# A change to a kernel

A Trainium2 kernel in raw Bass. Each change is traced through the code before it is run; then its result is given, and at the end why.

## The inputs

From the reference program:

~~~python
D_MODEL = 1024
BATCH = 1
SEQ = 256
DEPTH = 2
CTX_LEN = 256
GRID_W = 64
HEAD_DIM = 64
MIX_W = D_MODEL
A_HEADS = D_MODEL // (4 * HEAD_DIM)
A_DK = HEAD_DIM // 2
A_DV = HEAD_DIM
A_W = A_HEADS * HEAD_DIM
B_HEADS = 3 * D_MODEL // (8 * HEAD_DIM)
B_KV_HEADS = 2
B_W = B_HEADS * HEAD_DIM
B_KV_W = B_KV_HEADS * HEAD_DIM
C_HEADS = 3 * D_MODEL // (8 * HEAD_DIM)
C_W = C_HEADS * HEAD_DIM
WIN_H = 8
WIN_W = 16
Q_BLOCK = 128
ROPE_THETA = 10000.0
EPS = 1e-6
SPLIT_SIZES = (A_W, A_W, A_W, A_W, B_W, B_KV_W, B_KV_W, B_W, C_W, C_W, C_W, C_W)
IN_W = sum(SPLIT_SIZES)
N_MIXERS = 2
RMS_EPS = 1e-6
LN_EPS = 1e-5
GMLP_EXPAND = 2
GMLP_WIDTH = GMLP_EXPAND * D_MODEL
GMLP_CHUNK = 128
GMLP_GROUPS = 8
GMLP_GROUP_WIDTH = GMLP_WIDTH // GMLP_GROUPS
HEADS_PER_GROUP = D_MODEL // HEAD_DIM
DILATED_GROUPS = ((128, 1), (512, 4), (2048, 16))
N_DIL_GROUPS = len(DILATED_GROUPS)
ATTN_WIDTH = HEADS_PER_GROUP * HEAD_DIM
ATTN_BLOCK = 128
N_A_LAYERS = (DEPTH + 1) // 2
def setup_inputs(seed=0):
    out = dict(first_inputs(seed))
    for name, value in second_inputs(seed + 1).items():
        if name != "x":
            out[name + "_2"] = value
    return out
def setup_inputs(seed=0):
    import zlib
    import numpy as np
    out = dict(_drawn_inputs(seed))
    spreads = {}
    factors = {'norm_g': 4.282,
     'b_ada': 4.317,
     'diff_q_norm': 8.0,
     'diff_k_norm': 8.0,
     'lambda_q1': 5.256,
     'lambda_k1': 7.892,
     'lambda_q2': 8.0,
     'lambda_k2': 8.0,
     'diff_subln': 6.096,
     'gqa_q_norm': 8.0,
     'gqa_k_norm': 8.0,
     'nat_q_norm': 8.0,
     'nat_k_norm': 8.0,
     'nat_rpb': 8.0,
     'a_ln_b_2': 30.265,
     'norm_post_2': 4.885,
     'a_ln_g_2': 8.0,
     'a_b_s_2': 4.253}
    for name, (base, spread) in spreads.items():
        noise = np.random.default_rng([zlib.crc32(name.encode()), seed]).standard_normal(out[name].shape)
        drawn = base * np.exp(spread * noise) if base else spread * noise
        out[name] = jnp.asarray(drawn.astype(out[name].dtype))
    for name, factor in factors.items():
        out[name] = (out[name] * factor).astype(out[name].dtype)
    return out
~~~

## The kernel

This version passes the check below. Parts that the changes do not touch are left out, as marked.

~~~python
import math
from contextlib import ExitStack
import numpy as np
import concourse.bass as bass
from concourse import mybir
F32 = mybir.dt.float32
F32R = mybir.dt.float32r
ALU = mybir.AluOpType
ACT = mybir.ActivationFunctionType
AX = mybir.AxisListType.X
P = 128
D = 1024
SEQ = 256
KT = D // P
NC = 512
HD = 64
# ... lines 17 to 20 left out
GRID_W, WIN_H, WIN_W = 64, 8, 16
# ... lines 22 to 25 left out
WORK_W = 20736
# ... lines 27 to 36 left out
PROJ = {
    "in0": (7, 8), "out0": (2, 8), "in1": (7, 8), "out1": (2, 8),
    "gin": (12, 8), "gout": (2, 16), "din": (20, 8), "dout": (2, 8),
# ... lines 40 to 42 left out
FOLLOWING = {"out0": "in1", "out1": "gin", "gout": "din", "dout": None}
BIAS_ROWS_AT = [(1, 1), (1, 2), (1, 3), (2, 0), (2, 1), (2, 2), (3, 0), (3, 1)]
BIAS_ROWS_AFTER = {1: ("in0", 0, 3), 2: ("in0", 0, 3), 3: ("in0", 1, 0), 4: ("in0", 1, 2), 5: ("in0", 2, 0), 6: ("in0", 2, 2), 7: ("in0", 2, 3)}
GATED_TURNS = {("gin", 10, 1): 0, ("gin", 11, 1): 1, ("gout", 0, 0): 2, ("gout", 0, 1): 3}
HALF_TURNED = {19: 0, 20: 1}
# ... lines 48 to 55 stand in the diff
    return c in (0, 2) and tt in X_TILES
def tiles_of(ph):
    return ALL_TILES if ph in ("in0", "out0", "in1") else X_TILES
def columns_of(ph, c, tt):
    return IN1_CTX[c] if ph == "in1" and tt in CTX_TILES else (0, NC)
def pieces_of(ph):
    return [(ph, c, pair) for c in range(PROJ[ph][0]) for pair in range(PROJ[ph][1] // 2)]
def ada_pieces(layer, chunks):
    return [(f"ada{layer}", j, pair) for j in chunks for pair in range(KT // 2)]
RAW = 3
SPLIT = 4
FIRST_ROWS = (0, 2, 1, 3)
ADA_BESIDE = dict(zip(pieces_of("in0")[4:], ada_pieces(0, (4, 5)) + ada_pieces(1, range(4))))
ADA_READY = {p: was[:2] for p, was in zip(pieces_of("in0")[5:], ADA_BESIDE.values()) if was[2] == 3}
GATE_ROW_AFTER = {9: 0, 10: 1, 12: 2}
def first_pieces():
    ahead = pieces_of("in0") + [None] * SPLIT
    order = ahead[:2 * SPLIT]
    for n, p in enumerate(pieces_of("in0")[SPLIT:], SPLIT):
        order += [ahead[n + SPLIT], ADA_BESIDE[p]]
    return [p for p in order if p]
PIECES = (first_pieces() + ada_pieces(1, (4, 5)) + pieces_of("out0") + pieces_of("in1")
          + pieces_of("out1") + pieces_of("gin") + pieces_of("gout") + pieces_of("din") + pieces_of("dout"))
# ... lines 79 to 84 stand in the diff
FIRST_BESIDE = {"in0": (2, 1), "in1": (2, 1), "din": (11, 1)}
CHUNK_HEADS = {
    0: [(0, 256, 32, "A", 0), (256, 256, 32, "A", 1)],
    2: [(0, 384, 64, "B", 0), (384, 128, 64, "B", 1)],
    4: [(0, 384, 64, "C", 0), (384, 128, 64, "C", 1)],
# ... lines 90 to 97 left out
def kept_columns(ph, c, tt, col, n):
    lo, w = columns_of(ph, c, tt)
    if ph == "in1" and tt in CTX_TILES:
        need = {0: (256, 512), 1: (0, 256), 2: (384, 512), 3: (0, 128), 4: (384, 512), 5: (0, 512), 6: (0, 128)}[c]
        lo, hi = need
    else:
        hi = lo + w
    a, b = max(lo, col), min(hi, col + n)
# ... lines 106 to 123 left out
def steps_beside(ph):
    c0, pair0 = FIRST_BESIDE[ph]
    slots = [p for p in pieces_of(ph) if (p[1], p[2]) >= (c0, pair0)]
    if ph == "din":
        slots = slots[::2][:DIL_HEADS - 1]
    return {(p, 1): i for i, p in enumerate(slots)}
def steps_at(ph):
    slots = steps_beside(ph)
    if ph in FIRST_SCORES:
        slots[(FIRST_SCORES[ph], 1)] = -1
    return slots
def fill_of(layer):
    first = len(steps_beside(f"in{layer}"))
    tasks = {}
    if layer == 0:
        tasks = {first + i + i // 4: [("products", p)] for i, p in enumerate(ada_pieces(1, (4, 5)))}
        for i, j in ((0, 3), (5, 4), (10, 5)):
            tasks.setdefault(first + i, []).append(("ada", "ada1", j))
    units = units_of(layer)
    first = 44 if layer == 0 else 23
    tts = ALL_TILES if layer == 0 else X_TILES
    for i, tt in enumerate(tts):
        tasks.setdefault(first + i, []).append(("y", tt, 0))
# ... lines 147 to 149 left out
    for i in range(SPLIT):
        tasks.setdefault(first + 1 + (2 if layer == 0 else 1) * i, []).append(("split", i))
    return tasks
def output_beside(layer):
    p = pieces_of(f"out{layer}")[:4]
# ... lines 155 to 161 left out
    def at(self, key):
        assert key not in self.found, (self.name, key)
        self.value += self.step
        self.found[key] = self.value
        return self.sem, self.step
# ... lines 167 to 170 left out
def first_then_second_block(nc, a, out, known):
    counts = {}
    with ExitStack() as ctx:
        def sb(name, shape, dt=F32):
            return ctx.enter_context(nc.sbuf_tensor(name, shape, dt))
# ... lines 176 to 178 left out
        banks = [ctx.enter_context(nc.psum_tensor(f"bank{i}", [P, 512], F32)) for i in range(8)]
        raw = sb("raw", [P, RAW, 2, NC])
        w_hi = sb("w_hi", [P, SPLIT, 2, NC], F32R)
        w_lo = sb("w_lo", [P, SPLIT, 2, NC], F32R)
# ... lines 183 to 188 stand in the diff
        gains = sb("gains", [P, 2, 384])
        base_tab = sb("base_tab", [P, 2, 3, 48])
        tabs = sb("tabs", [P, 2 * 2 * 2 * 96])
        win_mask = sb("win_mask", [P, GRID_W])
# ... lines 193 to 196 left out
        a_scale = sb("a_scale", [P, KT, 2])
        small = sb("small", [P, 252])
        def region(at, shape):
            n = int(np.prod(shape))
# ... lines 201 to 206 stand in the diff
        nat_bias = region(14336, (C_HEADS, 6, GRID_W))
        skewed = [work[0:BIAS_LINES, 14336 + SKEW_ROWS * BIAS_W * i:14336 + SKEW_ROWS * BIAS_W * (i + 1)] for i in range(2)]
        rpb_lines = work[0:BIAS_LINES, 14336 + 2 * SKEW_ROWS * BIAS_W:14336 + 2 * SKEW_ROWS * BIAS_W + RPB_W]
        ada_gate = region(16640, (3, D))
        ada_sums = region(19712, (2, NC))
        ada_first = region(0, (4, KT // 2, 2, NC))
        cpad = region(16384, (KT, 32))
        ada_rows = [region(16640 + NC * i, (NC,)) for i in range(2)]
# ... lines 215 to 259 left out
        landed = [sem(f"landed{i}", 16) for i in range(RAW)]
# ... lines 261 to 266 left out
        weights_hi, weights_lo, piece_used = sem("weights_hi"), sem("weights_lo"), sem("piece_used")
        ada_landed = {p: sem(f"ada_landed{i}", 16) for i, p in enumerate(ada_pieces(0, range(4)))}
# ... lines 269 to 290 left out
        def made_heads(u):
            if u[0] == "din":
# ... lines 293 to 353 left out
        def used_last(p):
            ph, c, pair = p
            if pair == PROJ[ph][1] // 2 - 1:
                return projected.seen((ph, c, tiles_of(ph)[-1]))
            return piece_used.seen(p)
# ... lines 359 to 362 left out
        def hT(part, ph, kt, tt):
            w = 512 if ph in ("in0", "out0", "in1") else SEQ
            kt = place_of(ph, kt)
            return part[:, kt * w + tt * P:kt * w + (tt + 1) * P]
# ... lines 367 to 421 left out
        def value_columns(kind, h):
            first, pair = {"A": (0, h // 2), "B": (256, 0), "C": (384, h // 2)}[kind]
# ... lines 424 to 433 left out
        def weight_source(p):
            ph, c, pair = p
# ... lines 436 to 443 left out
            elif ph == "gout":
                src, col = a["a_w_out_2"][0], c * NC
                pair = k_tile(ph, c, 2 * pair) // 2
# ... lines 447 to 452 left out
        def _(sp):
# ... lines 454 to 465 left out
            for n, p in enumerate(PIECES):
                if n >= RAW:
# ... lines 468 to 470 left out
                    else:
                        sp.wait_ge(*weights_hi.seen(was))
                        sp.wait_ge(*weights_lo.seen(was))
                sp.dma_start(raw[:, n % RAW, :, :], weight_source(p)).then_inc(*landed[n % RAW].at(p))
# ... lines 475 to 489 left out
            for tt in X_TILES:
                for c in range(2):
                    sp.wait_ge(*added.seen(("dout", c, tt)))
                    sp.dma_start(o[tt][:, c * NC:(c + 1) * NC], x[:, tt, c * NC:(c + 1) * NC]).then_inc(*stored.at((tt, c)))
            sp.wait_ge(*stored.seen((1, 1)))
        @block.tensor
        def _(pe):
            ring = [0]
            def ada_row(j):
                bank = take(pe, SCORE_BANKS[FIRST_ROWS.index(j) % 2], "ada_row", j)
                for p in ada_pieces(0, (j,)):
                    pe.wait_ge(*ada_landed[p].seen(p))
                    for k in range(2):
                        kt = 2 * p[2] + k
                        g = 32 * (kt % 4)
                        mm = pe.matmul(bank[g:g + 32, :], cpad[:, kt, :], ada_first[:, j, p[2], k, :], start=(kt < 4), stop=(kt >= 4))
                mm.then_inc(*ada_products_made.at(j))
            def ada_columns(j):
# ... lines 508 to 510 left out
                for i in range(4):
                    mm = pe.matmul(bank[:, 2 * i:2 * i + 2], ada_rows[at][:, i * P:(i + 1) * P], pick[:, :], start=(i == 0), stop=(i == 3))
                mm.then_inc(*ada_summed.at(("ada0", j)))
            def ada_total(name, j):
                if j < 4:
                    bank = take(pe, TURN_BANK, "ada", name, j)
                    pe.wait_ge(*ada_used((name, j, 3)))
                    for i in range(4):
                        for who in range(2):
                            mm = pe.matmul(bank[:, 2 * i + who:2 * i + who + 1], ada_sums[:, who, i * P:(i + 1) * P], ones[:, 0:1],
                                           start=(i == 0 and who == 0), stop=(i == 3 and who == 1))
                    mm.then_inc(*ada_summed.at((name, j)))
# ... lines 523 to 528 left out
            def norm_turns(ph, tt):
                turned.add((ph, tt))
                pe.wait_ge(*normed.seen((ph, tt)))
                for half in range(2):
                    bank = take(pe, 6 + half, "norm", ph, tt, half)
                    for i in range(4):
                        kt = half * 4 + i
                        mm = pe.transpose(bank[:, i * P:(i + 1) * P], xn[tt % 2][:, kt * P:(kt + 1) * P], ident[:, :])
                    mm.then_inc(*tpose.at((ph, tt, half)))
            def first_turn(tt, half):
                pe.wait_ge(*normed.seen(("in0", tt)))
                bank = take(pe, 6 + tt % 2, "norm", "in0", tt, half)
                for i in range(4):
                    kt = half * 4 + i
                    mm = pe.transpose(bank[:, i * P:(i + 1) * P], first_xn[tt][:, kt * P:(kt + 1) * P], ident[:, :])
                mm.then_inc(*tpose.at(("in0", tt, half)))
            def first_chunk(pieces):
                for half in range(2):
                    for tt in ALL_TILES:
# ... lines 548 to 550 left out
                        for p in pieces[2 * half:2 * half + 2]:
                            if tt == 0:
                                weights(p)
                            if p[2] % 2 and tt + 2 in ALL_TILES:
                                first_turn(tt + 2, half)
                            for k in range(2):
                                product("in0", 0, p, k, tt)
# ... lines 558 to 563 left out
            def y_turn(ph, src, tt, q):
                bank = take(pe, 6 + (tt if ph == "gout" else q) % 2, "y", ph, tt, q)
                for i in range(4):
                    kt = q * 4 + i
                    mm = pe.transpose(bank[:, i * P:(i + 1) * P], src[:, tt, kt * P:(kt + 1) * P], ident[:, :])
                mm.then_inc(*tpose.at((ph, tt, q)))
# ... lines 570 to 576 stand in the diff
                    ring[0] += 1
                if c == 0 and kt % 4 == 0:
                    pe.wait_ge(*h_hi_made.seen((ph, tt, kt // 4)))
                    pe.wait_ge(*h_lo_made.seen((ph, tt, kt // 4)))
                lo, w = columns_of(ph, c, tt)
# ... lines 582 to 590 stand in the diff
                    mm.then_inc(*piece_used.at(p))
            def weights(p):
                pe.wait_ge(*weights_hi.seen(p))
                pe.wait_ge(*weights_lo.seen(p))
            def head_turn(ph, c, tt):
# ... lines 596 to 601 left out
                for i in range(span[0] // P, (span[0] + span[1]) // P):
                    mm = pe.transpose(bank[:, i * P:(i + 1) * P], t[:, i * P:(i + 1) * P], ident[:, :])
                mm.then_inc(*tpose.at(("heads", ph, c, tt)))
            def project(ph, between=None, after_piece=None, chunk0=0):
                tts = tiles_of(ph)
                pairs = PROJ[ph][1] // 2
                for c in range(chunk0, PROJ[ph][0]):
                    pieces = [(ph, c, pair) for pair in range(pairs)]
# ... lines 610 to 615 stand in the diff
                            for p in pieces:
                                if p == pieces[-1] and normed_first and tt + 1 in tts and (ph, tt + 1) not in turned:
                                    norm_turns(ph, tt + 1)
                                if tt == tts[0]:
                                    weights(p)
                                for k in range(2):
                                    product(ph, c, p, k, tt)
# ... lines 623 to 629 stand in the diff
                        weights(p)
                        if len(tts) == 4 and n in (0, pairs - 1):
                            for tt in tts:
                                for k in range(2):
                                    product(ph, c, p, k, tt)
# ... lines 635 to 640 left out
                        if after_piece:
                            after_piece((p, 1))
                    for tt in tts if ending else ():
                        if tt == 3:
                            norm_turns(FOLLOWING[ph], 0)
# ... lines 646 to 652 stand in the diff
                    if between:
                        between(c)
            def by_half(ph, c, p, n, after_piece):
                tts = tiles_of(ph)
                for k in range(2):
                    for tt in tts:
                        product(ph, c, p, k, tt)
# ... lines 660 to 664 left out
            def output_products(layer, work):
                for tt, p in work:
                    if tt == 0:
                        weights(p)
                    for k in range(2):
                        product(f"out{layer}", 0, p, k, tt)
            def attention1(layer):
# ... lines 672 to 676 left out
                def score(u, i):
# ... lines 678 to 684 left out
                    for m in range(2 if kind == "A" else 1):
# ... lines 686 to 696 left out
                        mm = pe.matmul(bank[:, k0:512], qkT[base:base + d, tq, qt * P:(qt + 1) * P],
                                       qkT[base:base + d, tk, k0:512], start=True, stop=True)
                        mm.then_inc(*scores.at((u, m)))
                def turn(i):
# ... lines 701 to 704 left out
                    for j in range(kt0, 4):
                        mm = pe.transpose(bank[:, j * P:(j + 1) * P], probs[prob_slot(layer, u, 0)][:, j * P:(j + 1) * P], ident[:, :])
                    mm.then_inc(*probs_turned.at(u))
                def attend(i):
# ... lines 709 to 718 left out
                    for j in range(kt0, 4):
                        mm = pe.matmul(bank[:, 0:P], pT[i % 2][:, j * P:(j + 1) * P],
                                       vals[:, j, vcol:vcol + P], start=(j == kt0), stop=(j == 3))
                    mm.then_inc(*attended.at(u))
# ... lines 723 to 743 left out
            def attention2():
# ... lines 745 to 747 left out
                def score(*pair):
                    for i in pair:
                        qt, h = units[i]
                        if h in (0, DIL_HEADS // 2) and qt == 0:
                            for c in ([7, 6, 4, 3, 1, 0] if h == 0 else [18, 17, 15, 14, 12, 11]):
                                for tt in X_TILES:
                                    pe.wait_ge(*heads_turned.seen(("din", c, tt)))
# ... lines 755 to 758 left out
                    for g in range(DIL):
                        for i in pair:
# ... lines 761 to 764 left out
                            mm = pe.matmul(bank_of("dscore", i, second)[:, at:at + nk], dqkT[base:base + HD, g * 16 + h // 2, qt * P:(qt + 1) * P],
                                           dqkT[base:base + HD, g * 16 + 8 + h // 2, 0:nk], start=True, stop=True)
                            if g == DIL - 1:
                                mm.then_inc(*scores.at(("dil", i)))
                def turn(i, part):
                    n = DIL * (units[i][0] + 1)
                    lo = 4 * part
                    if lo < n:
                        pe.wait_ge(*exps.seen(("dil", i)))
                        bank = take(pe, TURN_BANK if i + 1 < solo or (i + part) % 2 else 0, "dpT", i, part)
                        for t in range(lo, min(lo + 4, n)):
                            mm = pe.transpose(bank[:, (t - lo) * P:(t - lo + 1) * P], probs2[i % 3][:, t * P:(t + 1) * P], ident[:, :])
                        mm.then_inc(*probs_turned.at(("dil", i, part)))
                def attend(i):
                    qt, h = units[i]
                    if h in (0, DIL_HEADS // 2) and qt == 0:
                        for c in ([8, 5, 2] if h == 0 else [19, 16, 13]):
                            for tt in X_TILES:
                                pe.wait_ge(*values_kept.seen(("din", c, tt)))
# ... lines 784 to 787 left out
                    for t in range(n):
                        g, kt = t // (qt + 1), t % (qt + 1)
                        mm = pe.matmul(bank[:, 0:P], pT2[i % 2][:, t * P:(t + 1) * P],
                                       dvals[:, kt, g, h // 2 * P:(h // 2 + 1) * P], start=(t == 0), stop=(t == n - 1))
                    mm.then_inc(*attended.at(("dil", i)))
                def step(i):
# ... lines 794 to 803 left out
                    if i in HALF_TURNED:
                        for j in (14, 15):
                            pe.wait_ge(*y_made.seen(("dil", j)))
                        y_turn("dout", dgate, HALF_TURNED[i], 0)
# ... lines 808 to 816 left out
            def dout_beside(i):
                if i < 0:
                    return
                pieces = pieces_of("dout")[:4]
                def products(tt, of):
                    for p in of:
                        if tt == 0:
                            weights(p)
                        for k in range(2):
                            product("dout", 0, p, k, tt)
                if i == 0:
                    products(0, pieces[:2])
                    return
                products(1, pieces[:1])
                for j in (30, 31):
                    pe.wait_ge(*y_made.seen(("dil", j)))
                for tt in X_TILES:
                    y_turn("dout", dgate, tt, 1)
                products(1, pieces[1:2])
                for tt in X_TILES:
                    products(tt, pieces[2:])
# ... lines 838 to 850 left out
            for layer in range(2):
# ... lines 852 to 855 left out
                for tt in tts[-2 if layer == 0 else -1:]:
                    output_products(layer, [(tt, p) for p in pieces_of(ph)[:4]])
# ... lines 858 to 860 left out
            def spatial_step(c):
                if c == 0:
                    pe.wait_ge(*setup_p.seen("ws"))
                    for half in range(2):
                        bank = take(pe, 6 + half, "ws", half)
                        for i in range(4):
                            mm = pe.transpose(bank[:, i * P:(i + 1) * P], ws_raw[:, half * 4 + i, :], ident[:, :])
                        mm.then_inc(*tpose.at(("ws", half)))
                if 6 <= c <= 9:
# ... lines 870 to 874 left out
                    for tt in X_TILES:
                        bank = take(pe, 6 + tt, "spatial", j, tt)
                        for i in range(2):
                            g = 2 * j + i
                            mm = pe.matmul(bank[:, i * 256:(i + 1) * 256], ws_T[:, g, :], gv[:, tt, g * 256:(g + 1) * 256],
                                           start=True, stop=True)
                        mm.then_inc(*spatial.at((j, tt)))
            def gated_turns(place):
                if place[1] and place[0] in GATED_TURNS:
                    q = GATED_TURNS[place[0]]
                    for tt in X_TILES:
                        pe.wait_ge(*gated.seen(("z", q, tt)))
                        y_turn("gout", gu, tt, q)
            project("gin", spatial_step, gated_turns)
            project("gout", None, gated_turns)
            project_with("din", attention2(), dout_beside)
            project("dout", chunk0=1)
        @block.scalar
        def _(act):
            at = [0]
            def split_until(n):
# ... lines 896 to 904 stand in the diff
                act.activation(junk, x[:, tt, half * NC:(half + 1) * NC], ACT.Square, accum_out=sm(SS + 2 * tt + half)) \
                    .then_inc(*squares.at((ph, tt, half)))
                act.wait_ge(*squares.seen((ph, tt, half)))
            def norm_tile(ph, tt):
                bias = ph in ("in0", "in1")
                v = vt[tt % 2]
                act.wait_ge(*tpose.seen((ph, tt, 1)))
                if tt >= 2:
                    act.wait_ge(*h_lo_made.seen((ph, tt - 2, 1)))
                if bias and tt == 0:
                    act.wait_ge(*ada_scale_made.seen((ph, 1)))
                for i in range(4):
                    kt = 4 + i
                    who = 0 if tt in X_TILES else 1
                    ins = act.activation(v[:, kt * P:(kt + 1) * P], bank_of("norm", ph, tt, 1)[:, i * P:(i + 1) * P],
                                         ACT.Identity, scale=norm_scale(ph, kt, who),
                                         bias=ada_cols[:, kt, who:who + 1] if bias else 0.0)
                ins.then_inc(*scaled_a.at((ph, tt)))
                act.wait_ge(*scaled_v.seen((ph, tt)))
                for half in range(2):
                    if half == 1:
                        act.wait_ge(*scaled_a.seen((ph, tt)))
                    act.activation(hT4(h_hi, ph, half * 4, tt), v[:, half * 512:(half + 1) * 512].rearrange("p (k t) -> p k t", k=4),
# ... lines 928 to 942 stand in the diff
                for tt in tiles_of(following)[1:]:
                    norm_tile(following, tt)
            def y_part(ph, tt, q):
                act.wait_ge(*tpose.seen((ph, tt, q)))
                act.activation(hT4(h_hi, ph, q * 4, tt), bank_of("y", ph, tt, q)[:, :].rearrange("p (k t) -> p k t", k=4),
                               ACT.Copy).then_inc(*h_hi_made.at((ph, tt, q)))
            def process_in(ph, c, beside, turned):
                for tt in tiles_of(ph):
# ... lines 951 to 957 left out
                    if c in CHUNK_VALUES:
                        col, n, place = CHUNK_VALUES[c]
                        steps.append((vals[:, tt, place:place + n], bank[:, col:col + n], ACT.Copy))
# ... lines 961 to 964 left out
                    if span:
# ... lines 966 to 969 left out
                        if c == 2 and a_ == 0:
                            a_ = 384
                            steps.append((heads[tt][:, 0:a_].rearrange("p (i k d) -> p k i d", k=B_KV, d=HD),
                                          bank[:, 0:a_].rearrange("p (k i d) -> p k i d", k=B_KV, d=HD), ACT.Copy))
                        steps.append((heads[tt][:, a_:b_], bank[:, a_:b_], ACT.Copy))
                    for out_ap, in_ap, f in steps:
                        last = act.activation(out_ap, in_ap, f)
                    last.then_inc(*values_kept.at(u))
# ... lines 978 to 980 left out
            def square_heads(ph, c, k):
                if ph == "din" or c < 0 or k >= len(tiles_of(ph)):
# ... lines 983 to 992 left out
            def turned_heads(ph, c, tt):
# ... lines 994 to 998 left out
                if ph == "din":
# ... lines 1000 to 1005 left out
                if ph != "din" and not roped(c, tt):
# ... lines 1007 to 1017 left out
                act.activation(dst[:, tile0 + t0:tile0 + t0 + n, tt * P:(tt + 1) * P],
                               bank_of("heads", ph, c, tt)[:, t0 * P:(t0 + n) * P].rearrange("p (k t) -> p k t", k=n),
                               ACT.Copy).then_inc(*heads_turned.at((ph, c, tt)))
            def project(ph, process, after_piece=None, turns=None):
                pairs = PROJ[ph][1] // 2
                tts = tiles_of(ph)
                limit = SPLIT_AT[(ph, 0, 0)] + PROJ[ph][0] * pairs if ph == "in0" else len(SPLITS)
# ... lines 1025 to 1031 stand in the diff
                            turned_heads(ph, *at[0])
                        if after_piece:
                            after_piece((p, 0))
                        if ph in ("in0", "in1"):
                            square_heads(ph, c - 1, n + 2)
                        if turns:
                            turns(p)
                        if n < pairs - 1:
                            split_until(min(limit, SPLIT_AT[p] + SPLIT + 1))
                        if n < pairs - 1 and at[1] and at[1][1] in tts:
                            turned_heads(ph, *at[1])
                        if n < pairs - 1 or not after_piece:
                            if n == pairs - 1:
                                split_until(min(limit, SPLIT_AT[p] + SPLIT + (1 if ph in FOLLOWING else 0)))
                                process(ph, c)
                                split_until(min(limit, SPLIT_AT[p] + SPLIT + 1))
                        else:
                            process(ph, c, lambda: after_piece((p, 1)),
                                    lambda: turned_heads(ph, *at[1]) if at[1] and at[1][1] in tts else None)
                            split_until(min(limit, SPLIT_AT[p] + SPLIT + 1))
                            continue
                        if after_piece:
                            after_piece((p, 1))
            def attention1(layer):
# ... lines 1056 to 1079 left out
                def keep_turned(i):
# ... lines 1081 to 1085 left out
                    act.activation(pT[i % 2][:, k0:512], bank_of("pT", u)[:, k0:512], ACT.Copy).then_inc(*pT_a.at(u))
# ... lines 1087 to 1096 left out
                def step(i):
# ... lines 1098 to 1103 left out
                    for task in fill.get(i, ()):
                        if task[0] == "y":
                            y_part(f"out{layer}", *task[1:])
                        if task[0] == "split":
                            split_until(SPLIT_AT[(f"out{layer}", 0, 0)] + task[1] + 1)
# ... lines 1109 to 1126 left out
            def first_h_hi(tt, half):
                act.wait_ge(*first_scaled(tt, half))
                act.activation(hT4(h_hi, "in0", half * 4, tt), first_vt[half][tt % 2].rearrange("p (k t) -> p k t", k=4),
                               ACT.Copy).then_inc(*h_hi_made.at(("in0", tt, half)))
# ... lines 1131 to 1154 left out
            for layer in range(2):
                ph = f"out{layer}"
                y_part(ph, tiles_of(ph)[-1], 1)
                following = FOLLOWING[ph]
# ... lines 1159 to 1169 left out
            def process_gin(ph, c):
                if c == 1:
                    for half in range(2):
                        act.wait_ge(*tpose.seen(("ws", half)))
                        act.activation(ws_T[:, half * 4:half * 4 + 4, :], bank_of("ws", half)[:, :].rearrange("p (g t) -> p g t", g=4),
                                       ACT.Copy).then_inc(*setup_a.at("ws_turned" + str(half)))
                for tt in X_TILES:
# ... lines 1177 to 1179 left out
                    if c < 4:
                        act.activation(gv[:, tt, c * NC:(c + 1) * NC], bank[:, :], ACT.Gelu).then_inc(*values_kept.at(u))
                    elif c < 8:
                        act.activation(gu[:, tt, (c - 4) * NC:(c - 3) * NC], bank[:, :], ACT.Gelu).then_inc(*values_kept.at(u))
# ... lines 1184 to 1207 left out
            def squares_after_post(tt):
                for half in range(2):
                    act.wait_ge(*added.seen(("gout", half, tt)))
                    square("din", tt, half)
            project("gout", process_post, None, gated_turns)
            end_of("gout", lambda tt: post_tile("gout", 1, tt), squares_after_post)
            def process_din(ph, c, beside, turned):
                col = DIN_COLS[c]
                for tt in X_TILES:
# ... lines 1217 to 1223 left out
                    if col >= 18:
                        act.activation(dgate[:, tt, (col - 18) * NC:(col - 17) * NC], src, ACT.Silu).then_inc(*values_kept.at(u))
# ... lines 1226 to 1233 left out
            def dil_keep(i):
                qt = dil_unit(i)[0]
                for part in range(qt + 1):
# ... lines 1237 to 1239 left out
                    lo, n = (512, 256) if part else (0, 512 if qt else 384)
                    act.activation(pT2[i % 2][:, lo:lo + n], bank_of("dpT", i, part)[:, 0:n], ACT.Copy).then_inc(*pT_a.at(("dil", i, part)))
# ... lines 1242 to 1256 left out
        def _(pool):
# ... lines 1258 to 1389 left out
            norm("gin")
            pool.wait_ge(*out_scaled.seen(("out1", 1, 1)))
# ... lines 1392 to 1406 left out
            def post(ph):
                for tt in X_TILES:
                    if ph == "gout" and tt:
                        norm("din", (0,))
# ... lines 1411 to 1415 left out
            post("gout")
            norm("din", (1,))
            pool.wait_ge(*added.seen(("gout", 1, 1)))
            pool.dma_start(post_gain, a["norm_post_2"][1:2, :].broadcast_to([P, D])).then_inc(*start_loads["post"].at(1))
            for c in range(20):
                for tt in X_TILES:
                    u = ("din", c, tt)
# ... lines 1423 to 1426 left out
            post("dout")
        @block.vector
        def _(dve):
            at = [0]
            def split_until(n):
# ... lines 1432 to 1439 stand in the diff
                slot = PIECE_AT[p] % RAW
                dve.wait_ge(*landed[slot].seen(p))
                if pair == 0:
                    before = {("ada0", 4): None, ("ada0", 5): ("ada0", 4, 1), ("ada1", 0): ("ada0", 5, 1), ("ada1", 5): ("ada1", 4, 0)}.get((name, j), (name, j - 1))
                    if before:
                        dve.wait_ge(*ada_summed.seen(before))
                for k in range(2):
                    for who in ada_whos(name, j):
                        to, w, c = ada_sums[:, who, :], raw[:, slot, k, :], cvec[:, 2 * pair + k, who:who + 1]
                        if pair == 0 and k == 0:
                            dve.tensor_scalar(to, w, c, None, ALU.mult).then_inc(*ada_vector.at((*p, k, who)))
                            continue
                        dve.wait_ge(*ada_vector.seen((*p, 0, who) if k else (name, j, pair - 1, 1, who)))
                        dve.scalar_tensor_tensor(to, w, c, to, ALU.mult, ALU.add).then_inc(*ada_vector.at((*p, k, who)))
            def ada_keep(name, j):
# ... lines 1455 to 1466 left out
                if j >= 4:
                    dve.wait_ge(*start_loads["gate_bias"].seen(2))
                    for who in ada_whos(name, j):
                        to = ada_gate[:, 2 * layer + who, (j - 4) * NC:(j - 3) * NC]
                        dve.wait_ge(*ada_summed.seen((name, j, who)))
                        dve.tensor_tensor(to, to, bank_of("ada", name, j, who)[:, :], ALU.add).then_inc(*ada_kept.at((name, j, who)))
            def normalise(ph, tt):
                dve.wait_ge(*rstd.seen((ph, tt)))
                if tt >= 2 and ph != "in0":
                    dve.wait_ge(*tpose.seen((ph, tt - 2, 1)))
                dve.tensor_scalar(first_xn[tt] if ph == "in0" else xn[tt % 2], x[:, tt, :], sm(RS + tt), None, ALU.mult).then_inc(*normed.at((ph, tt)))
            def norm_tile(ph, tt):
                bias = ph in ("in0", "in1")
                v = vt[tt % 2]
                who = 0 if tt in X_TILES else 1
                dve.wait_ge(*tpose.seen((ph, tt, 0)))
                if bias and tt == 0:
                    dve.wait_ge(*ada_scale_made.seen((ph, 0)))
                for i in range(4):
                    src, dst = bank_of("norm", ph, tt, 0)[:, i * P:(i + 1) * P], v[:, i * P:(i + 1) * P]
                    if bias:
                        ins = dve.tensor_scalar(dst, src, norm_scale(ph, i, who), ada_cols[:, i, who:who + 1], ALU.mult, ALU.add)
                    else:
                        ins = dve.tensor_scalar(dst, src, norm_scale(ph, i, who), None, ALU.mult)
                ins.then_inc(*scaled_v.at((ph, tt)))
                if tt + 2 in tiles_of(ph):
                    normalise(ph, tt + 2)
                for half in range(2):
                    dve.wait_ge(*h_hi_made.seen((ph, tt, half)))
                    hi = hT4(h_hi, ph, half * 4, tt).bitcast(F32)
                    dve.tensor_tensor(hT4(h_lo, ph, half * 4, tt), v[:, half * 512:(half + 1) * 512].rearrange("p (k t) -> p k t", k=4),
                                      hi, ALU.subtract).then_inc(*h_lo_made.at((ph, tt, half)))
# ... lines 1499 to 1519 stand in the diff
                dve.wait_ge(*h_hi_made.seen((ph, tt, q)))
                src = bank_of("y", ph, tt, q)[:, :].rearrange("p (k t) -> p k t", k=4)
                dve.tensor_tensor(hT4(h_lo, ph, q * 4, tt), src, hT4(h_hi, ph, q * 4, tt).bitcast(F32), ALU.subtract) \
                    .then_inc(*h_lo_made.at((ph, tt, q)))
            def project(ph, process, after_piece=None):
                pairs = PROJ[ph][1] // 2
                limit = SPLIT_AT[(ph, 0, 0)] + PROJ[ph][0] * pairs if ph == "in0" else len(SPLITS)
# ... lines 1527 to 1533 stand in the diff
                        first_block = ph in ("in0", "in1")
                        if first_block:
                            process(ph, c - 1, (n + 2,), ("sum",) if n < pairs - 1 else ("sum", "finish"))
                        if p in ADA_READY:
# ... lines 1538 to 1540 left out
                        if first_block and c != 1 and n < pairs - 1:
                            process(ph, c - 1, (n + 2,), ("finish",))
                        if n < pairs - 1:
                            split_until(min(limit, SPLIT_AT[p] + SPLIT + 1))
                        if first_block and c == 1 and n < pairs - 1:
# ... lines 1546 to 1548 left out
                        if n == pairs - 1:
                            split_until(min(limit, SPLIT_AT[p] + SPLIT + (1 if ph in FOLLOWING else 0)))
                            process(ph, c)
                            split_until(min(limit, SPLIT_AT[p] + SPLIT + 1))
            def process_in(ph, c, stages=(0, 1), parts=("sum", "finish")):
# ... lines 1554 to 1557 left out
                def sum_squares(tt):
                    u = (ph, c, tt)
                    lo, w = head_span(*u)
                    dve.wait_ge(*head_sq.seen(u))
                    dve.tensor_reduce(ss_of(tt % 2, w // d), sq[:, lo:lo + w].rearrange("p (n d) -> p n d", d=d), AX, ALU.add) \
                        .then_inc(*head_sum.at(u))
                def scale(tt):
                    u = (ph, c, tt)
                    lo, w = head_span(*u)
                    t = heads[tt][:, lo:lo + w].rearrange("p (n d) -> p n d", d=d)
# ... lines 1568 to 1570 left out
                def finish(tt):
                    u = (ph, c, tt)
                    lo, w = head_span(*u)
# ... lines 1574 to 1578 left out
                    for col, w_, _, name, q in CHUNK_HEADS[c]:
                        k = kept_columns(ph, c, tt, col, w_)
                        if not k:
                            continue
# ... lines 1583 to 1587 left out
                    t = heads[tt][:, lo:lo + w]
                    ins = dve.tensor_tensor(t, t, swapped[0][:, lo:lo + w], ALU.add)
# ... lines 1590 to 1598 left out
            def out_tile(ph, c, tt):
                u = (ph, c, tt)
                who = 2 if ph == "out1" else 0 if tt in X_TILES else 1
                dve.wait_ge(*projected.seen(u))
                dve.tensor_tensor(out_part[tt % 2], bank_of("proj", *u)[:, :], ada_gate[:, who, c * NC:(c + 1) * NC], ALU.mult) \
                    .then_inc(*out_scaled.at(u))
                dve.wait_ge(*out_scaled.seen(u))
                dve.tensor_tensor(x[:, tt, c * NC:(c + 1) * NC], x[:, tt, c * NC:(c + 1) * NC], out_part[tt % 2], ALU.add) \
# ... lines 1607 to 1712 left out
            def first_h_lo(tt, half):
                dve.wait_ge(*h_hi_made.seen(("in0", tt, half)))
                hi = hT4(h_hi, "in0", half * 4, tt).bitcast(F32)
                dve.tensor_tensor(hT4(h_lo, "in0", half * 4, tt), first_vt[half][tt % 2].rearrange("p (k t) -> p k t", k=4),
                                  hi, ALU.subtract).then_inc(*h_lo_made.at(("in0", tt, half)))
# ... lines 1718 to 1771 left out
            for layer in range(2):
                lam_init = 0.8 - 0.6 * math.exp(-0.3 * layer)
                e1, e2 = sm(LAM_EXP + 2 * layer), sm(LAM_EXP + 2 * layer + 1)
                dve.tensor_tensor(sm(NLAM + layer), e2, e1, ALU.subtract).then_inc(*setup_v.at(("lam", layer)))
# ... lines 1776 to 1780 left out
            end_of("out0", out_tile)
# ... lines 1782 to 1784 left out
            end_of("out1", out_tile)
            def process_gin(ph, c):
                if c < 4:
                    for tt in X_TILES:
                        dve.wait_ge(*values_kept.seen((ph, c, tt)))
                        dve.bn_stats(sm(STATS + 24 * tt + 6 * c, 6), gv[:, tt, c * NC:(c + 1) * NC]).then_inc(*stats.at((c, tt)))
# ... lines 1791 to 1826 left out
            def post_tile(ph, c, tt):
                if c == 0:
                    return
                dve.wait_ge(*start_loads["post"].seen(0 if ph == "gout" else 1))
# ... lines 1831 to 1839 left out
            end_of("gout", post_tile)
            dve.wait_ge(*start_loads["dil_tab"].seen(0))
            dve.wait_ge(*start_loads["dil_mask"].seen(0))
            def process_din(ph, c):
                for tt in X_TILES:
# ... lines 1845 to 1859 left out
                    rope_product(dve, swapped[tt], bank, 0, 512, NC, HD, tabs[:, t + HD:t + 2 * HD]).then_inc(*dil_rope.at(u))
# ... lines 1861 to 1891 left out
                    dve.scalar_tensor_tensor(g, bank_of("dout", j)[:, h % 2 * HD:(h % 2 + 1) * HD], sm(DRZ + j % 4), g, ALU.mult, ALU.mult) \
# ... lines 1893 to 1900 left out
                post_tile("dout", 1, tt)
# ... lines 1902 to 1906 left out
def _constants():
# ... lines 1908 to 1925 left out
    first = np.clip(q - WIN_W // 2, 0, GRID_W - WIN_W)
# ... lines 1927 to 1945 left out
~~~

## The check

Each version is built for the chip and then run in the instruction-level simulator with its race detector on. The run must end, and the outputs must be finite and agree with the reference within bounds. A version can fail by a data race, a semaphore race, a deadlock, NaN or inf, wrong values, a read of memory that it has not written, or a refusal by the build. The simulator fills memory that was never written with NaN and refuses most reads of bytes that still belong to an earlier tile.

## Change 1, to the kernel above

~~~diff
--- before.py
+++ after.py
@@ -48,8 +48,12 @@
 FIRST_TURNED = {(1, 2, 1): 0, (1, 3, 0): 1, (1, 3, 1): 2, (2, 0, 0): 3}
 TURNED_AFTER = {(2, 0): 0, (2, 1): 1, (3, 0): 2, (3, 1): 3}
 def turned_at(ph, c, n, k):
-    if ph == "din" or c > 2:
-        return (c - 1, TURNED_AFTER[(n, k)]) if c and (n, k) in TURNED_AFTER else None
+    if ph == "din":
+        if c == 2 and n == 0:
+            return 0, k
+        return (c - 1, TURNED_AFTER[(n, k)]) if c > 1 and (n, k) in TURNED_AFTER else None
+    if c > 2:
+        return (c - 1, TURNED_AFTER[(n, k)]) if (n, k) in TURNED_AFTER else None
     tt = FIRST_TURNED.get((c, n, k))
     return None if tt is None else (0, tt)
 def roped(c, tt):
@@ -79,6 +83,17 @@
 PIECE_AT = {p: n for n, p in enumerate(PIECES)}
 SPLITS = [p for p in PIECES if not p[0].startswith("ada")]
 SPLIT_AT = {p: n for n, p in enumerate(SPLITS)}
+EXTRA_BLOCKS = {
+    ("gin", 0, 0): (4096, 5120, 6144, 7168, 14336, 15360, 16640, 17664),
+    ("gout", 1, 4): (0, 1024, 2048, 3072, 16384, 17408, 18432, 19456),
+    ("din", 0, 0): tuple(range(4096, 12288, 1024)),
+}
+EXTRA = {(ph, c, pair + i): at[2 * i:2 * i + 2] for (ph, c, pair), at in EXTRA_BLOCKS.items() for i in range(4)}
+RING = [p for p in SPLITS if p not in EXTRA]
+RING_AT = {p: n for n, p in enumerate(RING)}
+WIDE = ("gin", "din")
+SECOND_TURNED = {"gin": ("gin", 1, 0), "din": ("din", 1, 1)}
+ENDING = {"out0": 4, "out1": 4, "gout": 8, "dout": 4}
 BESIDE = ("in0", "in1", "din")
 SCORE_BANKS, TURN_BANK, OUT_BANK = (4, 5), 6, 7
 FIRST_SCORES = {"in0": ("in0", 2, 0), "in1": ("in1", 2, 0)}
@@ -183,6 +198,8 @@
         x = sb("x", [P, 4, D])
         h_hi = sb("h_hi", [P, 4096], F32R)
         h_lo = sb("h_lo", [P, 4096], F32R)
+        with nc.sbuf_tensor("work_r", [P, WORK_W], F32R) as work_r:
+            pass
         work = sb("work", [P, WORK_W])
         stage = sb("stage", [P, STAGE_W])
         ident = sb("ident", [P, P])
@@ -201,6 +218,11 @@
             v = work[:, at:at + n]
             names = " ".join("abcd"[:len(shape)])
             return v.rearrange(f"p ({names}) -> p {names}", **{k: s for k, s in zip("abcd", shape)}) if len(shape) > 1 else v
+        def w_slot(p):
+            if p in EXTRA:
+                return tuple(work_r[:, at:at + 2 * NC].rearrange("p (k n) -> p k n", k=2) for at in EXTRA[p])
+            s = RING_AT[p] % SPLIT
+            return w_hi[:, s, :, :], w_lo[:, s, :, :]
         qkT = region(0, (14, 512))
         vals = region(7168, (4, V_W))
         gate = region(10240, (4, D))
@@ -570,7 +592,7 @@
             def product(ph, c, p, k, tt):
                 kts = PROJ[ph][1]
                 kt = p[2] * 2 + k
-                s = SPLIT_AT[p] % SPLIT
+                high, low = w_slot(p)
                 if kt == 0:
                     n = 4 if ph in BESIDE else 6
                     take(pe, ring[0] % n, "proj", ph, c, tt)
@@ -582,9 +604,9 @@
                 bank = bank_of("proj", ph, c, tt)[:, lo:lo + w]
                 first, last = kt == 0, kt == kts - 1
                 at = k_tile(ph, c, kt)
-                pe.matmul(bank, hT(h_hi, ph, at, tt), w_lo[:, s, k, lo:lo + w], start=first, stop=False)
-                pe.matmul(bank, hT(h_lo, ph, at, tt), w_hi[:, s, k, lo:lo + w], start=False, stop=False)
-                mm = pe.matmul(bank, hT(h_hi, ph, at, tt), w_hi[:, s, k, lo:lo + w], start=False, stop=last)
+                pe.matmul(bank, hT(h_hi, ph, at, tt), low[:, k, lo:lo + w], start=first, stop=False)
+                pe.matmul(bank, hT(h_lo, ph, at, tt), high[:, k, lo:lo + w], start=False, stop=False)
+                mm = pe.matmul(bank, hT(h_hi, ph, at, tt), high[:, k, lo:lo + w], start=False, stop=last)
                 if last:
                     mm.then_inc(*projected.at((ph, c, tt)))
                 elif k == 1 and tt == tiles_of(ph)[-1]:
@@ -610,6 +632,19 @@
                     if c == 0 and ph == "in0":
                         first_chunk(pieces)
                         continue
+                    if ph in WIDE and c == 0:
+                        for tt in tts:
+                            for p in pieces_of(ph)[:8]:
+                                if tt == 0:
+                                    if p == SECOND_TURNED[ph]:
+                                        norm_turns(ph, 1)
+                                    weights(p)
+                                for k in range(2):
+                                    product(ph, p[1], p, k, tt)
+                    if ph in WIDE and c < 2:
+                        if between:
+                            between(c)
+                        continue
                     if c == 0 and pairs <= SPLIT:
                         normed_first = ph in ("in1", "gin", "din")
                         for tt in tts:
@@ -623,7 +658,7 @@
                         if between:
                             between(c)
                         continue
-                    ending = pieces[-SPLIT:] if ph in FOLLOWING and c == PROJ[ph][0] - 1 else []
+                    ending = pieces[-ENDING[ph]:] if ph in FOLLOWING and c == PROJ[ph][0] - 1 else []
                     for n, p in enumerate(pieces):
                         if p in ending:
                             continue
@@ -646,7 +681,7 @@
                         for p in ending:
                             if tt == tts[0]:
                                 weights(p)
-                            if tt == tts[-1] and p == ending[-1] and FOLLOWING[ph]:
+                            if tt == tts[-1] and p == ending[5 if ph == "gout" else 3] and FOLLOWING[ph]:
                                 norm_turns(FOLLOWING[ph], 1 if tt == 3 else 0)
                             for k in range(2):
                                 product(ph, c, p, k, tt)
@@ -896,9 +931,9 @@
                 for i in range(at[0], min(n, len(SPLITS))):
                     p = SPLITS[i]
                     act.wait_ge(*landed[PIECE_AT[p] % RAW].seen(p))
-                    if i >= SPLIT:
-                        act.wait_ge(*used_last(SPLITS[i - SPLIT]))
-                    act.activation(w_hi[:, i % SPLIT, :, :], raw[:, PIECE_AT[p] % RAW, :, :], ACT.Copy) \
+                    if p in RING_AT and RING_AT[p] >= SPLIT:
+                        act.wait_ge(*used_last(RING[RING_AT[p] - SPLIT]))
+                    act.activation(w_slot(p)[0], raw[:, PIECE_AT[p] % RAW, :, :], ACT.Copy) \
                         .then_inc(*weights_hi.at(p))
                 at[0] = max(at[0], n)
             def square(ph, tt, half):
@@ -928,15 +963,26 @@
                                    ACT.Copy).then_inc(*h_hi_made.at((ph, tt, half)))
             def end_of(ph, process_tile, squares_of):
                 following, tts = FOLLOWING[ph], tiles_of(ph)
+                first = SPLIT_AT[(following, 0, 0)]
+                if len(tts) == 2:
+                    process_tile(0)
+                    if ph == "gout":
+                        split_until(first + 2)
+                    squares_of(0)
+                    split_until(first + (2 if ph == "out1" else 5))
+                    norm_tile(following, 0)
+                    split_until(first + (4 if ph == "out1" else 6))
+                    process_tile(1)
+                    split_until(first + (4 if ph == "out1" else 7))
+                    squares_of(1)
+                    split_until(first + 8)
+                    norm_tile(following, 1)
+                    return
                 for tt in tts[:-1]:
                     process_tile(tt)
                     squares_of(tt)
-                first = SPLIT_AT[(following, 0, 0)]
-                if len(tts) == 4:
-                    norm_tile(following, 0)
+                norm_tile(following, 0)
                 split_until(first + SPLIT - 1)
-                if len(tts) == 2:
-                    norm_tile(following, 0)
                 process_tile(tts[-1])
                 squares_of(tts[-1])
                 split_until(first + SPLIT)
@@ -1025,7 +1071,7 @@
                 for c in range(PROJ[ph][0] - (1 if FOLLOWING.get(ph) and pairs <= SPLIT else 0)):
                     for n in range(pairs):
                         p = (ph, c, n)
-                        if ph in FOLLOWING and c == PROJ[ph][0] - 1 and n >= pairs - SPLIT:
+                        if ph in FOLLOWING and c == PROJ[ph][0] - 1 and n >= pairs - ENDING[ph]:
                             continue
                         at = [turned_at(ph, c, n, k) for k in range(2)]
                         if at[0] and at[0][1] in tts:
@@ -1432,8 +1478,8 @@
                 for i in range(at[0], min(n, len(SPLITS))):
                     p = SPLITS[i]
                     dve.wait_ge(*weights_hi.seen(p))
-                    dve.tensor_tensor(w_lo[:, i % SPLIT, :, :], raw[:, PIECE_AT[p] % RAW, :, :],
-                                      w_hi[:, i % SPLIT, :, :].bitcast(F32), ALU.subtract).then_inc(*weights_lo.at(p))
+                    high, low = w_slot(p)
+                    dve.tensor_tensor(low, raw[:, PIECE_AT[p] % RAW, :, :], high.bitcast(F32), ALU.subtract).then_inc(*weights_lo.at(p))
                 at[0] = max(at[0], n)
             def ada_products(p):
                 name, j, pair = p
@@ -1499,21 +1545,27 @@
             def end_of(ph, process_tile):
                 following, tts = FOLLOWING[ph], tiles_of(ph)
                 first = SPLIT_AT[(following, 0, 0)]
+                if len(tts) == 2:
+                    process_tile(ph, 1, 0)
+                    split_until(first + (1 if ph == "out1" else 2))
+                    normalise(following, 0)
+                    split_until(first + (2 if ph == "out1" else 3))
+                    norm_tile(following, 0)
+                    split_until(first + (2 if ph == "out1" else 6))
+                    process_tile(ph, 1, 1)
+                    split_until(first + (4 if ph == "out1" else 7))
+                    normalise(following, 1)
+                    split_until(first + 8)
+                    norm_tile(following, 1)
+                    return
                 for tt in tts[:-1]:
                     process_tile(ph, 1, tt)
                     if tt:
                         normalise(following, tt - 1)
-                if len(tts) == 2:
-                    normalise(following, 0)
-                if len(tts) == 4:
-                    norm_tile(following, 0)
+                norm_tile(following, 0)
                 split_until(first + SPLIT - 1)
-                if len(tts) == 2:
-                    norm_tile(following, 0)
                 process_tile(ph, 1, tts[-1])
                 split_until(first + SPLIT)
-                if len(tts) == 2:
-                    normalise(following, 1)
                 for tt in tiles_of(following)[1:]:
                     norm_tile(following, tt)
             def y_part(ph, tt, q):
@@ -1527,7 +1579,7 @@
                 for c in range(PROJ[ph][0] - (1 if FOLLOWING.get(ph) and pairs <= SPLIT else 0)):
                     for n in range(pairs):
                         p = (ph, c, n)
-                        if ph in FOLLOWING and c == PROJ[ph][0] - 1 and n >= pairs - SPLIT:
+                        if ph in FOLLOWING and c == PROJ[ph][0] - 1 and n >= pairs - ENDING[ph]:
                             continue
                         if after_piece:
                             after_piece((p, 0))
~~~

### Trace

1. Hunks in order.
 - `turned_at`: din chunk 0 turns at (c=2, n=0, k). Chunk c-1 turns at the old places only for c > 1.
 - `EXTRA_BLOCKS`, `EXTRA`, `RING`, `RING_AT`, `WIDE`, `SECOND_TURNED`, `ENDING`: 12 pieces get private hi/lo slots of 1024 words in `work`. The others keep the ring of 4.
 - `work_r`: opened and closed before `work`, same width, F32R.
 - `w_slot`: gives (high, low) per piece.
 - `product`: reads `w_slot(p)`.
 - PE `project`: gin/din chunks 0 and 1 run together, tt outermost. `ending` takes `ENDING[ph]` pieces (8 for gout). The following norm turn is at `ending[5]` or `ending[3]`.
 - ACT `split_until`: writes `w_slot(p)[0]`, with a ring wait only for RING pieces.
 - ACT `end_of`: new order for two tiles.
 - ACT `project`: skips n >= pairs - ENDING.
 - DVE `split_until`, `end_of`, `project`: the same.

2. Do slot indices and extents hold? `at[2*i:2*i+2]` for i = 0..3 uses eight offsets per block, and each block has eight. gin,0,0 gets 4096/5120, and gin,0,3 gets 16640/17664, ending at 18688. gout,1,7 gets 18432/19456, ending at 20480, below 20736. din,0,3 gets 10240/11264, ending at 12288. `rearrange("p (k n) -> p k n", k=2)` on 1024 words gives [P, 2, 512], the shape of a raw slot. The extents close.

3. Is `work_r` the memory of `work`? It is freed at the end of its `with`, and `work` of the same byte size is allocated next, so it takes the freed place. The F32R writes then go through an F32R tensor, as `w_hi` does. DVE reads `high.bitcast(F32)` as before.

4. Is gin's block clear of live data during the end of out1? 4096..7168 is `qkT`, 7168..8192 is `vals`, 14336..16384 is `nat_bias`, and 16640..18688 is `ada_gate` rows 0 and 1. out1 uses `who = 2`, which is 18688..19712, so it is untouched. ACT splits gin's block only in `end_of("out1")`, after `y_part(ph, tiles_of(ph)[-1], 1)`, which waits on a PE transpose. MATMULs complete in program order (the Trainium skill's TensorE page), so the earlier score and attend reads have ended. DVE's low writes follow `weights_hi`. This closes.

5. Ring waits around gin. RING omits (gin,0,0..3), so (gin,1,0) follows out1's last pieces, and its predecessor four back is (out1,1,0). `used_last` gives `piece_used` there and `projected` for pair 3. In the end of out1 PE runs tt outermost and completes these without needing gin weights. (gin,2,0) is ring-preceded by (gin,1,0), whose `piece_used` comes when tt = 1 is finished. That is consistent.

6. PE gin start: tt 0, (gin,0,0..3), then `norm_turns(ph, 1)` before `weights((gin,1,0))`. DVE in `end_of("out1")` reaches first+4, then `normalise(following, 1)`, then first+8. ACT has `squares_of(1)` after first+4, then first+8. The first four pieces are available without the turn, and the turn without the later four. This closes.

7. gout is the phase with eight pairs and `ENDING` = 8. Number its pieces 0..15: (0,0..7) are 0..7 and (1,0..7) are 8..15. PE at c = 1: `ending = pieces[-8:]` is all eight, so the n loop continues past every one. The final loop is tt outer, and for tt = 0 it calls `weights(p)` for all of 8..15 before `projected(("gout",1,0))`. So pieces 12..15, which are the EXTRA ones (1,4..7), must be split before tile 0 can finish.

8. Which ACT call splits 12..15? In `project("gout", process_post, None, gated_turns)`, `after_piece` is None. At c=0, n=0 the call is `split_until(0+4+1)`, covering 0..4. At n=3 it is 8, covering 0..7. At n=6 it is 11, covering 0..10. At n=7 both calls give 7+4+1 = 12, covering 0..11; gout is in FOLLOWING, so the first already has the +1. At c=1, `range(PROJ[ph][0] - ...)` subtracts 0 because 8 > SPLIT, so the loop runs, but `n >= pairs - ENDING[ph]` is n >= 0 and every n meets `continue`. ACT leaves `project` with `at[0]` = 12, where gout piece 12 is unsplit. Before the change n = 0..3 of c = 1 ran and reached 8+3+5 = 16, which was exactly enough.

9. Does `end_of` make up for it? The next ACT statement is `end_of("gout", lambda tt: post_tile("gout", 1, tt), squares_after_post)`. With two tiles its first action is `process_tile(0)`, and only then comes `split_until(first + 2)`, which would sweep 12..15. The body of ACT's `post_tile` is left out. Its work is on the result of (gout,1,0), which does not exist before `projected(("gout",1,0))`.

10. Could DVE break the circle? DVE `project` has the same split calls for gout: it reaches 12 at (0,7) and skips all of c = 1. Its `end_of` starts with `process_tile(ph, 1, 0)`, the `post_tile` whose c = 1 path handles the last chunk of tile 0, before `split_until(first + 2)`. `weights_lo` for 12..15 comes only from DVE's split. Even if ACT did get ahead to `squares_after_post(0)`, that waits `added.seen(("gout", half, 0))` for both halves, which needs the finished chunk. DVE would still need to pass tile 0's post step before writing `low`.

11. The cycle: PE waits in `weights(("gout",1,4))` on `weights_hi` and `weights_lo`. DVE waits for gout chunk 1 tile 0 before it splits piece 12. ACT has the same order. SP stalls too: `raw` slots refill only after `weights_hi` and `weights_lo`. No other engine increments these semaphores. This is certain on every schedule, unless a left-out line of `post_tile` or `process_post` splits; nothing needed one there before.

12. din, briefly. Banks 0..3 take (0,tt0), (1,tt0), (0,tt1), (1,tt1), and chunk 0's heads now turn in c = 2. Whether the heads buffer is doubled for din is in left-out lines, so this stays open. `dqkT` writes follow the PE turns, which come after the EXTRA reads. The hang comes earlier than any of this.

13. Slots and aliasing hold. The fault met first is gout's last chunk, where pieces (1,4..7) are never split before both splitting engines turn to a tile that needs them. No data race precedes it in the printed lines. The forecast is a deadlock, with some doubt left for the unseen post-step lines.

Verdict before the run: it deadlocks (chance of passing: 10 in 100).

### Result

The version deadlocked.

~~~text
DeadlockException: Deadlock detected!
simulate(): machine quiescent with 29 timeline(s) still parked — deadlock:
  core 0 I-10627: parked on SemWait { wait: SyncWait { sync_type: semaphore, id: 167, ant_name: Some("values_kept"), wait_mode: sem_ge_imm, wait_value: Some(83), wait_reg: None }, receive_overhead_ns: 35 }
  core 0 I-12765: parked on SemWait { wait: SyncWait { sync_type: semaphore, id: 151, ant_name: Some("rstd"), wait_mode: sem_ge_imm, wait_value: Some(23), wait_reg: None }, receive_overhead_ns: 7 }
[cut]
~~~

## Trying a fix

Step 11 found this circle. `values_kept` at 83 likely counts tile 0 of gout chunk 1 (56 + 24 + 2 before it), and `rstd` at 23 its post norm; the other parked lines are cut. Both splitters need `split_until(first)` before `process_tile`.

~~~diff
--- before.py
+++ after.py
@@ -966,4 +966,5 @@
                 first = SPLIT_AT[(following, 0, 0)]
                 if len(tts) == 2:
+                    split_until(first)
                     process_tile(0)
                     if ph == "gout":
@@ -1547,4 +1548,5 @@
                 first = SPLIT_AT[(following, 0, 0)]
                 if len(tts) == 2:
+                    split_until(first)
                     process_tile(ph, 1, 0)
                     split_until(first + (1 if ph == "out1" else 2))
~~~

ACT and DVE now split (gout,1,4) to (gout,1,7) before waiting for tile 0, so PE can finish it. `raw` turns over because both engines advance together, and out1 should find nothing left to split. The later din waits appear acyclic when recounted. The risk lies in the private slots at 0 and 16384, whose other users are partly left out, and in din's delayed head turns. A pass is more likely than not. Chance of passing: 77 in 100.

The patched version passed the check.

The run confirms that the circle is gone and that no second fault was hidden behind it in the simulator; the patched version was not run on a chip. The patch cures the order and adds no dependence for gout, because tile 0 of gout needs those pieces anyway. The reading of 83 and 23 guesses at left-out lines, as "likely" says. The pass does not prove the out1 call needed; it likely finds nothing to split.

## Why change 1 failed

The deciding rule is that a wait must not depend on work that stands behind it on the waiting engine. It comes from the code: both splitting engines run their streams in order, and PE's tile 0 calls `weights(p)` for all eight pieces of gout chunk 1.

Before the change, trips n = 0 to 3 of chunk 1 protected these lines: they reached 8 + 3 + 5 = 16. A chip would hang too (not run). The Trainium skill's page on debugging hangs lists unsatisfiable semaphore waits among the usual causes.

The trace in hindsight. The forecast was right, and by the real cause. Steps 7 and 8 decided it, and their counts hold: 0 + 5, 3 + 5, 6 + 5 = 11, 7 + 5 = 12 and the old 8 + 3 + 5 = 16. Step 12 says "Banks 0..3 take (0,tt0), (1,tt0)"; the bank is `ring[0] % n`, and `ring[0]` carries over from earlier phases. With one bank per chunk and tile those take 28 + 8 + 28 + 4 + 24 + 4 = 96, a multiple of four, so the start at bank 0 holds, though the step did not count it. Steps 9 to 11 rested in part on left-out bodies of `post_tile`; the deadlock shows that no unseen line splits the pieces in time. Step 12's open doubt about the din heads buffer is settled for the simulator only, by the pass of the patched version, which keeps that code.

To carry over. When a change enlarges the set of pieces deferred to an end phase, recount how far each producing loop has got when its trips are skipped. Check that the remaining pieces are prepared before the first step that waits for a product of all of them.
